# A change to a kernel

A Trainium2 kernel in raw Bass. Each change is traced through the code before it is run; then its result is given, and at the end why.

## The inputs

From the reference program:

~~~python
D_MODEL = 1024
BATCH = 1
SEQ = 512
DEPTH = 2
N_EVEN = (DEPTH + 1) // 2
N_ODD = DEPTH // 2
EPS = 1e-6
GDN_HEADS = D_MODEL // 256
GDN_DK = 128
GDN_DV = 128
GDN_CONV = 4
GDN_CHUNK = 64
SB_HEADS = D_MODEL // 128
SB_DH = 64
SB_BLOCK = 128
RET_HEADS = D_MODEL // 256
RET_DK = 256
RET_DV = 512
RET_CHUNK = 128
ROPE_BASE = 10000.0
FFN_HIDDEN = ((8 * D_MODEL // 3 + 255) // 256) * 256
GDN_QK = GDN_HEADS * GDN_DK
GDN_VW = GDN_HEADS * GDN_DV
SB_W = SB_HEADS * SB_DH
HYB_SPLITS = (GDN_QK, GDN_QK, GDN_VW, GDN_VW, GDN_HEADS, GDN_HEADS, SB_W, SB_W, SB_W)
HYB_IN = sum(HYB_SPLITS)
CONV_CH = 2 * GDN_QK + GDN_VW
MIX_W = GDN_VW + SB_W
RET_QK = RET_HEADS * RET_DK
RET_VW = RET_HEADS * RET_DV
RET_SPLITS = (RET_QK, RET_QK, RET_VW, RET_VW)
RET_IN = sum(RET_SPLITS)
HEAD_DIM = 64
MOBA_HEADS = 8
MOBA_BLOCK = 256
MOBA_TOPK = 3
MOBA_QCHUNK = 16
DIFF_HEADS = 4
DIFF_HEAD_DIM = 64
DIL_HEADS = 8
DIL_CONFIGS = ((128, 1), (512, 4), (2048, 16))
DIL_BLOCK = 128
def setup_inputs(seed=0):
    out = dict(first_inputs(seed))
    for name, value in second_inputs(seed + 1).items():
        if name != "x":
            out[name + "_2"] = value
    return out
def setup_inputs(seed=0):
    import zlib
    import numpy as np
    out = dict(_drawn_inputs(seed))
    spreads = {}
    factors = {'sb_q_norm': 5.977,
     'sb_k_norm': 6.518,
     'even_norm1_2': 3.061,
     'diff_subln_2': 4.568,
     'odd_norm1_2': 8.0,
     'mla_q_norm_2': 8.0,
     'mla_kv_norm_2': 8.0,
     'ffn_norm_2': 2.99,
     'ffn_conv_b_2': 4.285}
    for name, (base, spread) in spreads.items():
        noise = np.random.default_rng([zlib.crc32(name.encode()), seed]).standard_normal(out[name].shape)
        drawn = base * np.exp(spread * noise) if base else spread * noise
        out[name] = __import__('jax').numpy.asarray(drawn.astype(out[name].dtype))
    for name, factor in factors.items():
        out[name] = (out[name] * factor).astype(out[name].dtype)
    return out
~~~

## The kernel

This version passes the check below. Parts that the changes do not touch are left out, as marked.

~~~python
from contextlib import ExitStack
import numpy as np
import concourse.bass as bass
from concourse import mybir
F32 = mybir.dt.float32
F32R = mybir.dt.float32r
ALU = mybir.AluOpType
ACT = mybir.ActivationFunctionType
P = 128
T = 512
NEG = -1.0e30
ADD, SUB, MUL, MAX, MIN = ALU.add, ALU.subtract, ALU.mult, ALU.max, ALU.min
# ... lines 13 to 22 left out
MOD = {"nm0": 0, "nf0": 24, "nm1": 48, "nf1": 72}
# ... lines 24 to 53 left out
    def up(self, signal, *event, by=1):
        sem = SHARED.get(signal, signal)
        self.n[sem] = self.n.get(sem, 0) + by
        if self.sems is None:
            assert self.events.setdefault(signal, (self.who, {}))[0] == self.who, signal
            assert event not in self.events[signal][1], (signal, event)
            self.events[signal][1][event] = self.n[sem]
            return None, by
        return self.sems[sem], by
# ... lines 63 to 67 left out
    def wait_ge(self, signal, *event):
        if self.sems is None:
            return
        sem, count = SHARED.get(signal, signal), self.events[signal][1][event]
        if self.passed.get(sem, 0) < count:
            self.passed[sem] = count
            self.e.wait_ge(self.sems[sem], count)
class Memory:
# ... lines 76 to 85 left out
        with nc.sbuf_tensor("Rf", [P, 16 * T], F32) as self.Rf:
            pass
        self.R = sb("R", 16 * T, F32R)
        with nc.sbuf_tensor("E", [P, 6 * T], F32) as self.E:
            pass
        self.R2 = sb("R2", 6 * T, F32R)
        self.cols = sb("cols", NCOL)
        self.cst = sb("cst", len(CONST) * P)
        self.eps = sb("eps", 2)
        self.mod = sb("mod", 96)
        self.acol = sb("acol", 16)
        self.csil = sb("csil", 8)
        self.sacc = sb("sacc", T)
        self.rs = sb("rs", T)
        self.crow = sb("tmp", 2 * T)
        self.tmp = [self.crow[:, i * T:(i + 1) * T] for i in range(2)]
        self.ada = [sb(f"ada{i}", 256)[:, :] for i in range(2)]
        self.FN = 11040 + 2 * P
        self.F = sb("F", self.FN)
        self.ps = [ctx.enter_context(nc.psum_tensor(f"ps{i}", [P, T], F32)) for i in range(8)]
        self.plan = slab_order()
        self.at = {(name, j): n for n, (name, j, _) in enumerate(self.plan)}
        n = len(HYBRID_SLABS) + 2
        self.slot = [i % 2 if i < n else (2, n % 2, (n + 1) % 2)[(i - n) % 3] for i in range(len(self.plan))]
        self.slot_before = [max((k for k in range(i) if self.slot[k] == self.slot[i]), default=None) for i in range(len(self.plan))]
    def k(self, name):
        i = CONST.index(name)
        return self.cst[:, i * P:(i + 1) * P]
    def col(self, name, i=0, n=1):
        return self.cols[:, COLS[name] + i:COLS[name] + i + n]
    def xc(self, n):
        return self.x[:, n * T:(n + 1) * T]
    def h(self, k):
        return self.hh[:, k * T:(k + 1) * T], self.hl[:, k * T:(k + 1) * T]
# ... lines 120 to 123 left out
    def f(self, at, n=T):
        assert at + n <= self.FN
        return self.F[:, at:at + n]
# ... lines 127 to 142 left out
def act_slab(e, s, m, n):
    if n >= len(m.plan):
        return
    size = m.plan[n][2]
    s.wait_ge(f"raw{m.slot[n]}", n)
    if n >= 2:
        s.wait_ge("tile", n - 2, "all")
    e.activation(m.whi[n % 2][:, 0:size], m.raw[m.slot[n]][:, 0:size], ACT.Copy).then_inc(*s.up("whi", n))
def dve_slab(e, s, m, n):
    if n >= len(m.plan):
        return
    size = m.plan[n][2]
    s.wait_ge(f"raw{m.slot[n]}", n)
    if n >= 2:
        s.wait_ge("tile", n - 2, "all")
    s.wait_ge("whi", n)
    e.tensor_tensor(m.wlo[n % 2][:, 0:size], m.raw[m.slot[n]][:, 0:size], m.whi[n % 2][:, 0:size].bitcast(F32), SUB).then_inc(*s.up("wlo", n))
def mm(e, out, l, r, start=True, stop=True):
    return e.matmul(out, l, r, start=start, stop=stop, skip_group_check=True)
# ... lines 162 to 169 left out
def pe_tiles(e, s, m, n, banks, src, ready):
    s.wait_ge("wlo", n)
    hi, lo = m.w(n)
# ... lines 173 to 186 left out
    elif func in (ACT.Silu, ACT.Gelu, ACT.Sigmoid):
        s.table = str(func)
    return func
def run(steps):
    for _ in steps:
        pass
def next_gain(m, st, n):
    return m.col(NEXT[st], n) if st in NEXT else m.acol[:, n:n + 1]
FOLDED = ("s1", "even", "c0", "odd")
def act_x(e, s, m, st, n):
    x = m.xc(n)
    if st is None:
        s.wait_ge(f"x_in{n}", n)
    else:
        s.wait_ge("x", st, n)
    if n == 0:
        e.activation(m.sacc[:, :], x, ACT.Square).then_inc(*s.up("sq", st, n))
    else:
        if n > 2:
            s.wait_ge("sacc", st, n - 2)
        e.activation(m.tmp[(n + 1) % 2], x, ACT.Square).then_inc(*s.up("sq", st, n))
    if st in NEXT or st in MODULATED:
        if st in MODULATED:
            s.wait_ge("acol", MODULATED[st], 1)
        e.activation(m.h(n)[0], x, ACT.Copy, scale=next_gain(m, st, n)).then_inc(*s.up("h_hi", st, n))
def pool_x(e, s, m, st, n):
    if 0 < n < (8 if st in FOLDED else 6):
        s.wait_ge("sq", st, n)
        if n > 1:
            s.wait_ge("sacc", st, n - 1)
        e.tensor_tensor(m.sacc[:, :], m.sacc[:, :], m.tmp[(n + 1) % 2], ADD).then_inc(*s.up("sacc", st, n))
def dve_x(e, s, m, st, n):
    if st in NEXT or st in MODULATED:
        s.wait_ge("h_hi", st, n)
        s.wait_ge("x", st, n)
        hi, lo = m.h(n)
        e.scalar_tensor_tensor(out=lo, in0=m.xc(n), scalar=next_gain(m, st, n), in1=hi.bitcast(F32), op0=MUL, op1=SUB).then_inc(*s.up("h_lo", st, n))
def pe_squares(e, s, m, st, bank):
    if st in FOLDED:
        s.wait_ge("sacc", st, 7)
        mm(e, m.ps[bank][:, :], m.k("ones"), m.sacc[:, :]).then_inc(*s.up("squares", st))
        return
    s.wait_ge("sacc", st, 5)
    mm(e, m.ps[bank][:, :], m.k("ones"), m.sacc[:, :], True, False)
    s.wait_ge("sq", st, 6)
    mm(e, m.ps[bank][:, :], m.k("ones"), m.tmp[1], False, False)
    s.wait_ge("sq", st, 7)
    mm(e, m.ps[bank][:, :], m.k("ones"), m.tmp[0], False, True).then_inc(*s.up("squares", st))
# ... lines 235 to 239 left out
    e.activation(out, ps, table(e, s, ACT.Ln), scale=scale, bias=m.eps[:, 0:1]).then_inc(*s.up(signal + "_ln", *event))
    s.wait_ge(signal + "_ln", *event)
    e.activation(out, out, table(e, s, ACT.Exp), scale=-0.5).then_inc(*s.up(signal, *event))
def act_rs(e, s, m, st, bank):
    table(e, s, ACT.Ln)
    s.wait_ge("squares", st)
    act_rsqrt(e, s, m, m.rs[:, :], m.ps[bank][:, :], 1.0 / 1024, "rs", st)
# ... lines 247 to 250 left out
    at, a = MOD[gain], m.acol[:, 0:8]
    s.wait_ge("mod", *MOD_ALL[gain])
    e.tensor_scalar(a, m.mod[:, at + 8:at + 16], 1.0, None, ADD).then_inc(*s.up("acol", gain, 0))
    s.wait_ge("acol", gain, 0)
    e.tensor_tensor(a, a, m.cols[:, COLS[gain]:COLS[gain] + 8], MUL).then_inc(*s.up("acol", gain, 1))
    s.wait_ge("acol", gain, 1)
def dve_shift_sums(e, s, m, st, n):
    at = MOD[MODULATED[st]]
# ... lines 259 to 268 left out
def pe_first_slab(e, s, m, st, n):
    s.wait_ge("wlo", n)
    hi, lo = m.w(n)
# ... lines 272 to 287 left out
def norm_slot(m, gain, n):
    return m.f(m.FN - T * (n % NORM_SLOTS[gain] + 1))
def dve_norm(e, s, m, st):
    gain = MODULATED[st]
    at, c = MOD[gain], m.acol[:, 8:10]
    slot = lambda n: norm_slot(m, gain, n)
# ... lines 294 to 296 left out
    for n in range(9):
        if n < 8:
            if n >= 6:
                s.wait_ge("h_lo_pool" if n % 2 else "h_hi", gain, n - 6)
            e.scalar_tensor_tensor(out=slot(n), in0=m.xc(n), scalar=m.acol[:, n:n + 1], in1=m.rs[:, :], op0=MUL, op1=MUL).then_inc(*s.up("normed", gain, n))
        if n and (n - 1) % 2 == 0:
            hi, lo = m.h(n - 1)
            s.wait_ge("h_hi", gain, n - 1)
            e.scalar_tensor_tensor(out=lo, in0=slot(n - 1), scalar=m.mod[:, at + n - 1:at + n], in1=hi.bitcast(F32), op0=ADD, op1=SUB).then_inc(*s.up("h_lo", gain, n - 1))
def act_norm(e, s, m, st, first):
    gain = MODULATED[st]
    at = MOD[gain]
    for n in range(8):
        a, hi, b = norm_slot(m, gain, n), m.h(n)[0], m.mod[:, at + n:at + n + 1]
        s.wait_ge("normed", gain, n)
        if n < 7:
            s.wait_ge("first_k", st, n)
        else:
            s.wait_ge("tile", first, "all")
        e.activation(hi, a, ACT.Identity, bias=b).then_inc(*s.up("h_hi", gain, n))
        if n % 2:
            s.wait_ge("h_hi", gain, n)
            e.activation(a, a, ACT.Identity, bias=b).then_inc(*s.up("h_sum", gain, n))
def pool_norm(e, s, m, gain):
    for n in range(1, 8, 2):
        a, (hi, lo) = norm_slot(m, gain, n), m.h(n)
        s.wait_ge("h_sum", gain, n)
# ... lines 324 to 343 stand in the diff
        t = mm(e, m.ps[bank][:, c:c + 1], m.ada[acc][:, c * P:(c + 1) * P], m.k("ones")[:, 0:1])
    t.then_inc(*s.up("ada_sum", *key))
def dve_ada_bias(e, s, m, col, n, bank, signal, key):
    s.wait_ge(signal, *key)
# ... lines 348 to 366 stand in the diff
def act_start(e, s, m):
    e.dma_start(m.cols[:, :], m.dram["cols"]).then_inc(*s.dma("cols"))
    for n in range(4):
        e.dma_start(m.xc(n), m.dram["x"][n]).then_inc(*s.dma(f"x_in{n}", n))
    s.wait_ge("cols")
# ... lines 372 to 486 stand in the diff
T1, T2, CS, GS, TOEP = 6144, 7168, 8192, 9216, 0
ADA_F = [(0, j) for j in range(20, 24)] + [(1, j) for j in range(24)]
MOD_GATE = {"hyb": ("h", 23), "s0": ("f", 3), "ret": ("f", 27), "s1": ("f", 27)}
MODULATED = {"hyb": "nf0", "s0": "nm1", "ret": "nf1"}
NORM_SLOTS = {"nm0": 4, "nf0": 6, "nm1": 6, "nf1": 6}
MOD_ALL = {"nf0": ("h", 39), "nm1": ("f", 27), "nf1": ("f", 27)}
def dve_residual(e, s, m, st, slab, c, n, bank, gate, event):
    s.wait_ge("tile", slab, c)
    if gate is not None:
        s.wait_ge("mod", *MOD_GATE[st])
    x, ps = m.xc(n), m.ps[bank][:, :]
    if gate is None:
        e.tensor_tensor(x, ps, x, ADD).then_inc(*s.up("x", *event))
    else:
        e.scalar_tensor_tensor(out=x, in0=ps, scalar=m.mod[:, gate + n:gate + n + 1], in1=x, op0=MUL, op1=ADD).then_inc(*s.up("x", *event))
def pe_ffn(e, s, m, st):
    name, l, conv = FFN[st]
    prev = {"s0": "hyb", "s1": "ret"}.get(st)
    ready = h_ready(s, {"s0": "nf0", "s1": "nf1", "c0": "even", "c1": "odd"}[st])
    for half in range(2):
# ... lines 507 to 527 left out
        for n in range(8):
            slab = m.at[f"{name}out{half}", n]
            if n == 0 and half == 0:
                if conv:
                    s.wait_ge("rs", "even" if st == "c0" else "odd")
# ... lines 533 to 539 left out
def act_ffn(e, s, m, st):
    name, l, conv = FFN[st]
    for half in range(2):
        for j in range(11):
            u = 11 * half + j
            n = m.at[name + "in", u]
            if conv or u:
                act_slab(e, s, m, n + 1)
            if st == "s0" and u == 1:
                s.wait_ge("crow_in")
                e.activation(m.crow[:, :], m.crow[:, :], table(e, s, ACT.Silu)).then_inc(*s.up("crow"))
            if conv and u == 0:
                act_rs(e, s, m, "even" if st == "c0" else "odd", 4)
# ... lines 553 to 561 stand in the diff
def act_ffn_unit(e, s, m, st, u):
    name, l, conv = FFN[st]
    n, j, b = m.at[name + "in", u], u % 11, 2 * (u % 2)
    a = m.f(T1 + T * (u % 2))
    if conv:
        s.wait_ge("conv", st, u)
        if u >= 2:
            s.wait_ge("gated", st, u - 2)
        e.activation(a, m.f(CS + T * (u % 2)), table(e, s, ACT.Gelu)).then_inc(*s.up("gate", st, u))
    else:
        if u >= 2:
            s.wait_ge("gated", st, u - 2)
        if u == 0:
            s.wait_ge("first_gate", st)
            e.activation(a, a, table(e, s, ACT.Silu), bias=m.acol[:, 8:9]).then_inc(*s.up("gate", st, u))
        else:
            s.wait_ge("tile", n, 0)
            e.activation(a, m.ps[b][:, :], table(e, s, ACT.Silu)).then_inc(*s.up("gate", st, u))
    s.wait_ge("gated", st, u)
    if u >= 11:
        s.wait_ge("tile", m.at[name + "out0", 7], "all")
    e.activation(m.o(j)[0], m.f(T2 + T * (u % 2)), ACT.Copy).then_inc(*s.up("gated_hi", st, u))
def dve_ffn(e, s, m, st):
    name, l, conv = FFN[st]
    for half in range(2):
        for j in range(11):
# ... lines 588 to 595 left out
            else:
                dve_slab(e, s, m, n + 1)
                dve_norm(e, s, m, {"s0": "hyb", "s1": "ret"}[st])
                dve_first_unit(e, s, m, st, n)
            if j:
                dve_ffn_unit(e, s, m, st, u - 1)
            if st == "s1" and u == 5:
# ... lines 603 to 608 stand in the diff
            if half and st in MODULATED:
                if n == 0:
# ... lines 611 to 617 stand in the diff
    dve_x(e, s, m, st, 7)
def dve_first_unit(e, s, m, st, n):
    s.wait_ge("tile", n, "all")
    for bank, at, signal in ((0, T1, "first_gate"), (1, T2, "first_up")):
        e.tensor_tensor(m.f(at), m.ps[bank][:, :], m.rs[:, :], MUL).then_inc(*s.up(signal, st))
def dve_ffn_unit(e, s, m, st, u):
    name, l, conv = FFN[st]
    n, b = m.at[name + "in", u], 2 * (u % 2)
    a, out = m.f(T1 + T * (u % 2)), m.f(T2 + T * (u % 2))
    if conv:
# ... lines 628 to 630 left out
        s.wait_ge("rs", "even" if st == "c0" else "odd")
        if u >= 2:
            s.wait_ge("conv", st, u - 2)
        e.tensor_tensor(g, m.ps[b][:, :], m.rs[:, :], MUL).then_inc(*s.up("gate_g", st, u))
        s.wait_ge("gate_g", st, u)
        if u >= 2:
            s.wait_ge("gate", st, u - 2)
        e.tensor_scalar(c, g, w[2], m.col(f"fcb{l}", u), MUL, ADD).then_inc(*s.up("conv_k", st, u, 0))
        for k in (1, 2):
# ... lines 640 to 645 stand in the diff
        s.wait_ge("gate", st, u)
        e.scalar_tensor_tensor(out=out, in0=out, scalar=m.acol[:, 9:10], in1=a, op0=ADD, op1=MUL).then_inc(*s.up("gated", st, u))
        return
    else:
        s.wait_ge("gate", st, u)
    s.wait_ge("tile", n, "all")
    if u >= 2:
        s.wait_ge("gated_hi", st, u - 2)
        s.wait_ge("gated_lo", st, u - 2)
    e.tensor_tensor(out, m.ps[b + 1][:, :], a, MUL).then_inc(*s.up("gated", st, u))
def pool_ffn(e, s, m, st):
    name, l, conv = FFN[st]
    for u in range(22):
# ... lines 659 to 665 stand in the diff
        s.wait_ge("gated_hi", st, u)
        hi, lo = m.o(u % 11)
        e.tensor_tensor(lo, m.f(T2 + T * (u % 2)), hi.bitcast(F32), SUB).then_inc(*s.up("gated_lo", st, u))
        if st == "s1" and u == 6:
            s.wait_ge("bias_row", 1)
            e.dma_start(m.dram["toep"], m.f(TOEP + 1280, 640)[0:20, :].unsqueeze(1).to_broadcast([20, P, 640])).then_inc(*s.dma("toep"))
    for n in range(8):
        pool_x(e, s, m, st, n)
def sp_ffn(e, s, m, st):
    name = FFN[st][0]
    first = m.at[name + "in", 0]
# ... lines 677 to 685 left out
def dve_ffn_ada(e, s, m, st, n):
# ... lines 687 to 690 left out
    at = 48 * l + 2 * j
    s.wait_ge("crow")
    s.wait_ge(f"ada_in{i % 3}", i)
    for c in range(2):
        w = m.f(2048 * (i % 3) + 1024 * c, 1024)
        e.tensor_tensor_reduce(out=w, in0=w, in1=m.crow[:, :], scale=1.0, scalar=0.0, op0=MUL, op1=ADD,
                               accum_out=m.mod[:, at + c:at + c + 1]).then_inc(*s.up("ada_dot", i, c))
    s.wait_ge("ada_dot", i, 1)
    e.tensor_tensor(m.mod[:, at:at + 2], m.mod[:, at:at + 2], m.col("adab", at, 2), ADD).then_inc(*s.up("mod", "f", i))
# ... lines 700 to 714 left out
        run(pe_tiles(e, s, m, m.at[name, j], [mix_bank(st, j, c) for c in range(2)], m.o, ready))
# ... lines 716 to 727 left out
        if st in MODULATED and not half:
# ... lines 729 to 733 left out
        if st in MODULATED and not half and j == 3:
# ... lines 735 to 738 left out
        if not half and not (st in MODULATED and j == 2):
# ... lines 740 to 744 left out
def act_between(e, s, m, st, first):
    act_slab(e, s, m, first + 1)
    act_rs(e, s, m, st, 3)
    if st == "hyb":
        e.dma_start(m.crow[:, :], m.dram["crow"].to_broadcast([P, 1024])).then_inc(*s.dma("crow_in"))
    act_norm(e, s, m, st, first)
R_COS, R_SIN, R_DM, R_Q, R_M1, R_M2, R_O, R_V, R_A = 0, 512, 1024, 1536, 3584, 4096, 4608, 6656, 8704
# ... lines 752 to 755 left out
def pe_tok(e, s, m, n, banks, free, first=0, width=256):
    s.wait_ge("wlo", n)
    hi, lo = m.w(n)
    kc = hi.shape[1]
    for t in range(4):
        free(t)
        for k in range(kc):
            h = [a[:, t * P:(t + 1) * P] for a in m.h(k)]
            i = mm3_left(e, m.ps[banks[t]][:, 0:width], *h, hi[:, k, first:first + width], lo[:, k, first:first + width], k == 0, k == kc - 1)
        i.then_inc(*s.up("tile", n, t))
# ... lines 766 to 777 stand in the diff
        i.then_inc(*s.up("tile", n, t))
    s.also("tile", n, "all")
def pe_ret(e, s, m):
    ready = h_ready(s, "nm1")
    for h in range(4):
        qk = [m.at["retqk", 2 * h + n] for n in range(2)]
        for n in range(2):
# ... lines 785 to 793 left out
            run(pe_tiles(e, s, m, qk[n], (b, b + 1), m.h, ready))
        def v_free(t):
            if h == 2:
                s.wait_ge("x", "ret", "half", 4 + t)
            elif h and t:
                s.wait_ge("g", "ret", 4 * h - 4 + t)
# ... lines 800 to 812 stand in the diff
                s.wait_ge("a", h, c)
                s.wait_ge(V_BY[c % 2], "ret", h, c)
                t = mm(e, m.ps[d][:, c * P:], v[:, c, d * P:(d + 1) * P], m.f(R_AS[c], T - c * P), c == 0, c == 3)
            t.then_inc(*s.up("pv", h, d))
        for j in range(2):
            b = 4 + 2 * j
            run(pe_tiles(e, s, m, m.at["retg", 2 * h + j], (b, b + 1), m.h, ready))
            if j == 0:
                s.wait_ge("o_acc", h, 3)
                s.wait_ge("g", "ret", 4 * h)
                mm(e, m.ps[4][:, :], m.k("ones"), m.f(R_M1)).then_inc(*s.up("o_sq", h))
# ... lines 824 to 902 left out
            e.tensor_tensor(m1, p1, cos, MUL).then_inc(*s.up("rot_mul", h, n, 0))
            s.wait_ge("tile", i, 1)
            e.tensor_tensor(m2, p2, sin, MUL).then_inc(*s.up("rot_mul", h, n, 1))
            if h:
                s.wait_ge("scores", h - 1, 3)
            e.tensor_tensor(x2, p1, sin, MUL).then_inc(*s.up("rot_mul", h, n, 2))
            s.wait_ge("rot", h, 2 * n)
            e.tensor_tensor(m1, p2, cos, MUL).then_inc(*s.up("rot_mul", h, n, 3))
# ... lines 911 to 935 left out
            e.tensor_tensor(o, o, m2, MUL).then_inc(*s.up("on", "ret", 4 * h + d))
        if h % 2:
            dve_mix_out(e, s, m, "ret", f"reto{h // 2}", *(() if h == 3 else ("half",)))
def pool_ret(e, s, m):
# ... lines 940 to 943 left out
    for h in range(4):
# ... lines 945 to 952 left out
            e.tensor_tensor(x1, m1, m2, SUB).then_inc(*s.up("rot", h, 2 * n))
            s.wait_ge("rot_mul", h, n, 3)
            e.tensor_tensor(x2, x2, m1, ADD).then_inc(*s.up("rot", h, 2 * n + 1))
# ... lines 956 to 960 left out
        for d in range(4):
            hi, lo = m.o(4 * (h % 2) + d)
# ... lines 963 to 974 left out
A_PT, A_V, A_BIAS, A_QK = 3840, 5952, 8000, 9024
# ... lines 976 to 978 left out
        self.key, self.slot, self.stat, self.place, self.pt, self.second = key, slot, stat, place, pt, second
        self.slot_before, self.pt_before, self.turn, self.turned_with = slot_before, pt_before, turn, turned_with
    def p(self, m, c=None):
        at = self.slot * 1280
# ... lines 983 to 985 left out
    def st(self, m, i, c=None):
        at = A_ST + 16 * self.stat + 4 * i
        return m.f(at, 4) if c is None else m.f(at + c, 1)
def pe_pair_scores(e, s, m, groups, a, free=lambda bank: None):
# ... lines 990 to 1016 left out
    e.activation(g.p(m, c), g.p(m, c), table(e, s, ACT.Exp), bias=g.st(m, 1, c), accum_out=g.st(m, 2, c)).then_inc(*s.up("pexp", *g.key, c))
# ... lines 1018 to 1025 left out
def pe_turn(e, s, m, groups, before=lambda g, c: None):
# ... lines 1027 to 1033 left out
def turns_out(s, groups):
    def free(bank):
# ... lines 1036 to 1040 left out
def values_out(s, st):
    def free(bank):
        if bank in TOK_BANKS:
# ... lines 1044 to 1090 left out
    key = lambda i: (st, i) if i >= 0 else None
# ... lines 1092 to 1105 left out
def pe_h64(e, s, m, st):
    qk, v, bias, follow, prev = H64[st]
    ready = h_ready(s, prev)
    values = m.f(A_V, 2048).rearrange("p (c n) -> p c n", c=4)
    for what, i in h64_order():
# ... lines 1111 to 1136 left out
def act_h64(e, s, m, st):
    qk, v, bias, follow, prev = H64[st]
    values = m.f(A_V, 2048).rearrange("p (c n) -> p c n", c=4)
    for what, i in h64_order():
# ... lines 1141 to 1172 left out
def dve_h64(e, s, m, st):
    qk, v, bias, follow, prev = H64[st]
    values = m.f(A_V, 2048).rearrange("p (c n) -> p c n", c=4)
    for what, i in h64_order():
# ... lines 1177 to 1204 left out
def pool_h64(e, s, m, st):
    bias = H64[st][2]
# ... lines 1207 to 1213 left out
def sp_h64(e, s, m, st):
    qk, v, bias, follow, prev = H64[st]
    for what, i in h64_order():
        if what in ("qk", "v", "next"):
# ... lines 1218 to 1220 left out
def diff_group(h, n):
    key = lambda i, k: ("diff", i, k) if i >= 0 else None
    if n:
        slot, last = 2, key(h - 1, 0)
    else:
        slot, last = h % 2, key(h - 2, 0)
# ... lines 1227 to 1239 left out
    values = m.f(A_V, 2048).rearrange("p (c n) -> p c n", c=4)
    first = pe_out_first(e, s, m, "even", "eveno", even_ready(s), lambda n: s.wait_ge("qk", "diff", 3, n))
# ... lines 1242 to 1244 left out
    for what, i in diff_order():
# ... lines 1246 to 1283 left out
        slab, c = m.at[name + "0", n // 4], n % 4
# ... lines 1285 to 1289 left out
        hi, lo = m.w(slab)
# ... lines 1291 to 1300 left out
    slab = m.at[name + "1", 0]
    s.wait_ge("wlo", slab)
    hi, lo = m.w(slab)
# ... lines 1304 to 1310 left out
    slab = m.at[name + "1", 1]
    s.wait_ge("wlo", slab)
    hi, lo = m.w(slab)
# ... lines 1314 to 1329 left out
    slabs = m.at[name + "1", 0], m.at[name + "1", 1]
# ... lines 1331 to 1340 left out
    for half in range(2):
# ... lines 1342 to 1353 left out
    values = m.f(A_V, 2048).rearrange("p (c n) -> p c n", c=4)
# ... lines 1355 to 1357 left out
    for what, i in diff_order():
# ... lines 1359 to 1385 left out
    values = m.f(A_V, 2048).rearrange("p (c n) -> p c n", c=4)
# ... lines 1387 to 1396 left out
    for what, i in diff_order():
# ... lines 1398 to 1459 left out
    hi, lo = m.o(4 + h)
# ... lines 1461 to 1463 left out
    for what, i in diff_order():
        if what in ("qk", "v"):
# ... lines 1466 to 1469 left out
    key = lambda i: ("mla", i) if i >= 0 else ("odd", 8 + i)
# ... lines 1471 to 1499 left out
    first = pe_out_first(e, s, m, "odd", "oddo", odd_ready(s), lambda n: s.wait_ge("mv", 1, n))
# ... lines 1501 to 1544 left out
    free = turns_out(s, mla_pair(0) if p else ())
# ... lines 1546 to 1571 left out
        banks, turn, keys = (0, 1, 2), 3, (4, 5)
    else:
        s.wait_ge("mv", 0, 3)
        banks, turn, keys = (0, 1, 7), 2, (4, 3)
# ... lines 1576 to 1582 left out
    hi, lo = m.w(kv)
# ... lines 1584 to 1596 left out
        elif b in (0, 1):
# ... lines 1598 to 1706 left out
    half = lambda n: dve_out_half(e, s, m, "odd", "oddo", n)
# ... lines 1708 to 1764 left out
DELTA = [(2, 3), (4, 7)]
# ... lines 1766 to 1845 left out
ADA_BATCH = 4
# ... lines 1847 to 1873 left out
    at, order, slabs, before, held, last = dict.fromkeys(chains, 0), [], [], {}, False, None
# ... lines 1875 to 1924 left out
def pe_gdn_pre(e, s, m, h):
    ready, banks, u = h_ready(s, "nm0"), DELTA[h % 2], gdn_u(m, h)
# ... lines 1927 to 1978 left out
        e.tensor_scalar(out, a, w, None, MUL).then_inc(*s.up("conv", h, i, 0))
    else:
        s.wait_ge("conv", h, i, k - 1)
        e.scalar_tensor_tensor(out=out[:, k:], in0=a[:, 0:T - k], scalar=w, in1=out[:, k:], op0=MUL, op1=ADD).then_inc(*s.up("conv", h, i, k))
# ... lines 1983 to 2005 left out
def gate(m, name):
# ... lines 2007 to 2014 left out
    run(pe_tiles(e, s, m, n, (0,), m.h, h_ready(s, "nm0")))
# ... lines 2016 to 2089 left out
def pe_gdn_head(e, s, m, h):
    qT, kT, vT, sg = gdn_bufs(m, h)
    tmp, kbT, qdT, kbg, kdec, vb, M1, dec = gdn_u(m, h)
    S, vn, ident = M1[:, 0:P], [M1[:, P:2 * P], M1[:, 2 * P:3 * P]], m.k("ident")
# ... lines 2094 to 2135 left out
        half = lambda ap, n: ap.rearrange("p (b two s) -> p b two s", two=2, s=1 << v)[:, :, n, :]
# ... lines 2137 to 2184 left out
def act_gdn_head(e, s, m, h):
    qT, kT, vT, sg = gdn_bufs(m, h)
    tmp, kbT, qdT, kbg, kdec, vb, M1, dec = gdn_u(m, h)
# ... lines 2188 to 2229 left out
def dve_gdn_head(e, s, m, h):
    qT, kT, vT, sg = gdn_bufs(m, h)
    tmp, kbT, qdT, kbg, kdec, vb, M1, dec = gdn_u(m, h)
    S = M1[:, 0:P]
# ... lines 2234 to 2311 left out
def pool_gdn_head(e, s, m, h):
    qT, kT = gdn_bufs(m, h)[0:2]
    tmp, kbT, M1 = [gdn_u(m, h)[i] for i in (0, 1, 6)]
# ... lines 2315 to 2335 left out
    e.tensor_tensor(m.o(h)[1], qT, m.o(h)[0].bitcast(F32), SUB).then_inc(*s.up("o_lo", "hyb", h))
# ... lines 2337 to 2346 left out
def act_gdn(e, s, m, first):
    return delta_chain(first, lambda h: act_gdn_pre(e, s, m, h), lambda h: act_gdn_head(e, s, m, h))
def dve_gdn(e, s, m, first):
# ... lines 2350 to 2355 stand in the diff
def sp_gdn(e, s, m, first):
    return delta_chain(first, lambda h: sp_gdn_pre(e, s, m, h), lambda h: steps(HEAD_STEPS))
PRE_STEPS, HEAD_STEPS, STICK_STEPS, HEADS_STEPS = 9 + 9 + 5, 11 + 24 + 2 + 15 + 5, 2 * 4 + 4 * 15, 8 * 12
ADA_STEPS = 24 // ADA_BATCH * (ADA_BATCH + 1)
def stick_values(m):
    return m.f(H_V, 2048).rearrange("p (c n) -> p c n", c=4)
def stick_z(m, c=None):
    return m.E[:, H_Z:H_Z + 1280] if c is None else m.E[:, H_Z + SOFF[c]:H_Z + SOFF[c] + T - c * P]
def stick_sp(m, c=None):
    return m.E[:, H_SP:H_SP + 1280] if c is None else m.E[:, H_SP + SOFF[c]:H_SP + SOFF[c] + T - c * P]
def pe_stick(e, s, m):
    ready = h_ready(s, "nm0")
    for j in range(2):
        n = m.at["sbv", j]
        pe_dense_free(s, m, n)
        def free(t):
# ... lines 2372 to 2505 left out
def dve_stick_heads(e, s, m):
    for p in range(4):
        for hh in range(2):
# ... lines 2509 to 2530 left out
            hi, lo = m.o(4 + p)
# ... lines 2532 to 2546 left out
def pe_ada_chain(e, s, m):
    for j in range(16, 40, ADA_BATCH):
# ... lines 2549 to 2554 left out
        t.then_inc(*s.up("ada_sum", "h", last))
        yield
def ada_sum(m, j):
    return m.ada[j // 2 % 2][:, P * (j % 2):P * (j % 2) + P]
def dve_ada_chain(e, s, m):
    for j in range(16, 40, ADA_BATCH):
        yield from steps(ADA_BATCH)
        dve_ada_bias(e, s, m, j, ADA_BATCH, 6, "ada_sum", ("h", j + ADA_BATCH - 1))
        yield
def pool_ada_chain(e, s, m):
    w = m.Rf[:, 4 * T:6 * T].rearrange("p (k n) -> p k n", k=8)
    for j in range(16, 40):
        a = ada_sum(m, j)
        s.wait_ge("ada_in", j)
        e.tensor_tensor(w, w, m.csil[:, :].unsqueeze(2).to_broadcast([P, 8, P]), MUL).then_inc(*s.up("ada_h", "h", j, 0))
        for i, n in ((1, 4), (2, 2)):
# ... lines 2571 to 2584 stand in the diff
        if j < 39:
            s.wait_ge("ada_h", "h", j, 7)
            sp_ada(e, s, m, j + 1)
        if (j + 1) % ADA_BATCH == 0:
            yield
def sp_ada(e, s, m, j):
    e.dma_start(m.Rf[:, 4 * T:6 * T], m.dram["ada0h"][j - 16]).then_inc(*s.dma("ada_in", j))
# ... lines 2592 to 2597 left out
def pe_out_chain(e, s, m):
    for j in range(2):
# ... lines 2600 to 2602 left out
        hi, lo = m.w(slab)
# ... lines 2604 to 2635 left out
def pe_hyb_last(e, s, m):
# ... lines 2637 to 2639 left out
    hi, lo = m.w(slab)
# ... lines 2641 to 2651 left out
    hi, lo = m.w(slab)
# ... lines 2653 to 2657 left out
def dve_hyb_last(e, s, m):
    slabs = m.at["hybo1", 0], m.at["hybo1", 1]
# ... lines 2660 to 2899 left out
def slabs(W, order, width):
    K = W.shape[0]
    kc = K // P
    w = W.reshape(kc, P, W.shape[1])
    return np.stack([np.ascontiguousarray(w[:, :, o].transpose(1, 0, 2)).reshape(P, kc * len(o)) for o in order])
def half_slabs(W, order):
    return np.concatenate([slabs(W[512 * n:512 * n + 512], [o], 512) for o in order for n in range(2)])
def layout(a):
    r = np.arange
    two = lambda x, y, n=P: np.concatenate([r(x, x + n), r(y, y + n)])
# ... lines 2910 to 2916 stand in the diff
    o["ada0h"] = slabs(a["ada_w"][0][:, 2048:5120], run(3072, 128), 128)
    w = a["hyb_w_in"][0]
    o["ab"] = slabs(np.pad(w[:, 2048:2056], ((0, 0), (0, 120))), [r(128)], 128)
    o["gdn"] = slabs(w, [x for h in range(4) for x in (two(128 * h, 512 + 128 * h), two(1024 + 128 * h, 1536 + 128 * h))], 256)
    o["sbqk"] = slabs(w, [two(2056 + 128 * p, 2568 + 128 * p) for p in range(4)], 256)
    o["sbv"] = slabs(w, run(512, 256, 3080), 256)
    w = a["hyb_w_out"][0].reshape(8, P, 1024)
# ... lines 2924 to 2962 left out
    cols = {"nm0": c8(a["norm_mix"][0]), "nm1": c8(a["norm_mix"][1]), "nf0": c8(a["norm_ffn"][0]), "nf1": c8(a["norm_ffn"][1]),
# ... lines 2964 to 2988 left out
~~~

## The check

Each version is built for the chip and then run in the instruction-level simulator with its race detector on. The run must end, and the outputs must be finite and agree with the reference within bounds. A version can fail by a data race, a semaphore race, a deadlock, NaN or inf, wrong values, a read of memory that it has not written, or a refusal by the build. The simulator fills memory that was never written with NaN and refuses most reads of bytes that still belong to an earlier tile. The race detector takes semaphore waits and drains, with what follows from them, as order. Queue order serves between TensorE's matmuls and transposes, except in the row-tile case below; on another engine it does not order a compute instruction's write after an earlier compute instruction's read, whatever the distance. It also counts as data races, when nothing orders them, two engines on one PSUM bank and 32-partition quadrant, reads included; two matmuls from different row tiles of one tiling mode into one bank and quadrant; and two Pool instructions in which different Q7 cores both read or both write the same 16 partitions, the cores being counted from each operand's start partition. A wait on an engine's compute instruction covers its earlier compute instructions. Most reads of SBUF or PSUM bytes last written under another tensor's name are refused, padding included.

## Change 1, to the kernel above

~~~diff
--- before.py
+++ after.py
@@ -324,20 +324,8 @@
         e.tensor_tensor(lo, a, hi.bitcast(F32), SUB).then_inc(*s.up("h_lo_pool", gain, n))
 def h_ready(s, gain):
     def ready(k):
-        s.wait_ge("h_lo_pool" if gain in MOD and k % 2 else "h_lo", gain, k)
+        s.wait_ge("h_lo_pool" if gain in MODULATED.values() and k % 2 else "h_lo", gain, k)
     return ready
-def dve_ada(e, s, m, w, acc, key):
-    w = w.rearrange("p (k n) -> p k n", k=8)
-    a = m.ada[acc][:, 0:w.shape[2]]
-    for k in range(8):
-        if k:
-            s.wait_ge("ada_k", *key, k - 1)
-            e.scalar_tensor_tensor(out=a, in0=w[:, k, :], scalar=m.csil[:, k:k + 1], in1=a, op0=MUL, op1=ADD).then_inc(*s.up("ada_k", *key, k))
-        else:
-            s.wait_ge("csil")
-            e.tensor_scalar(a, w[:, 0, :], m.csil[:, 0:1], None, MUL).then_inc(*s.up("ada_k", *key, 0))
-        if k == 3:
-            yield
 def pe_ada(e, s, m, acc, n, bank, key, done="ada_k"):
     s.wait_ge(done, *key, 7)
     for c in range(n):
@@ -348,19 +336,26 @@
     e.tensor_tensor(m.mod[:, col:col + n], m.ps[bank][:, 0:n], m.col("adab", col, n), ADD).then_inc(*s.up("mod", *key))
 FIRST = (0, 4, 1, 5, 2, 6, 3, 7)
 ROW = 8192
+HALVES = (0, 64)
 def first_slab(m, j):
     if j < 4:
         a = m.f(2048 * j, 2048)
     else:
         a = m.E[:, 0:2048] if j == 4 else m.Rf[:, 2048 * (j - 5):2048 * (j - 4)]
     return a
+def silu_row(m):
+    return m.f(ROW, 1024)
+def first_x(m, n, tiles=1):
+    at = (12 + n % 4) * T
+    return m.Rf[:, at:at + tiles * T]
 def first_row(m, i):
-    return m.f(ROW + 256 * (i % 2), 256)[0:1, :]
+    at = 2048 + 256 * (i % 2)
+    return m.E[:, at:at + 256]
 def sp_start(e, s, m):
     for n in range(4, 8):
         e.dma_start(m.xc(n), m.dram["x"][n]).then_inc(*s.dma(f"x_in{n}", n))
     for j in FIRST:
-        if j == 3:
+        if j == 1:
             sp_slab(e, s, m, 0)
         e.dma_start(first_slab(m, j), m.dram["ada0"][j]).then_inc(*s.dma(f"first{j}"))
     sp_slab(e, s, m, 1)
@@ -372,115 +367,124 @@
     s.wait_ge("eps")
     e.activation(m.csil[:, :], m.col("c", 0, 8), table(e, s, ACT.Silu)).then_inc(*s.up("csil"))
     for n in range(8):
-        act_x(e, s, m, None, n)
+        s.wait_ge(f"x_in{n}", n)
+        if n > 2:
+            s.wait_ge("first_sum", n - 2)
+        e.activation(m.tmp[(n + 1) % 2] if n else m.sacc[:, :], m.xc(n), ACT.Square).then_inc(*s.up("sq", None, n))
+        if n == 5:
+            for c in range(2):
+                s.wait_ge("silu_mm", c)
+                e.activation(silu_row(m)[:, c * T:(c + 1) * T], m.ps[c][:, :], ACT.Copy).then_inc(*s.up("silu_row", c))
     act_row(e, s, m, 0)
-    act_rs(e, s, m, None, 0)
-    act_row(e, s, m, 1)
+    act_rs(e, s, m, None, 7)
+    act_slab(e, s, m, 0)
     act_start_norm(e, s, m, 0)
-    act_row(e, s, m, 2)
-    act_start_norm(e, s, m, 1)
-    act_slab(e, s, m, 0)
-    act_start_norm(e, s, m, 2)
-    act_row(e, s, m, 3)
-    act_start_norm(e, s, m, 3)
+    for i in range(1, 4):
+        act_row(e, s, m, i)
+        act_start_norm(e, s, m, i)
 def act_row(e, s, m, i):
     s.wait_ge("mod_mm", i)
     if i >= 2:
         s.wait_ge("mod_turn", i - 2)
-    e.activation(first_row(m, i), m.ps[1 + i % 2][0:1, 0:256], ACT.Copy).then_inc(*s.up("mod_row", i))
+    e.activation(first_row(m, i), m.ps[2 + i % 2][:, 0:256], ACT.Copy).then_inc(*s.up("mod_row", i))
 def act_start_norm(e, s, m, i):
-    for n in (2 * i, 2 * i + 1):
-        a, hi, b = norm_slot(m, "nm0", n), m.h(n)[0], m.mod[:, n:n + 1]
-        s.wait_ge("normed", "nm0", n)
-        e.activation(hi, a, ACT.Identity, bias=b).then_inc(*s.up("h_hi", "nm0", n))
-        if n % 2:
-            s.wait_ge("h_hi", "nm0", n)
-            e.activation(a, a, ACT.Identity, bias=b).then_inc(*s.up("h_sum", "nm0", n))
-def dve_start(e, s, m):
-    s.wait_ge("cols")
-    for what in ("scale 0", "scale 1", "norm 0", "scale 2", "norm 1", "norm 2", "slab 0", "low 2", "scale 3", "norm 3"):
-        what, i = what.split()
-        i = int(i)
-        if what == "slab":
-            dve_slab(e, s, m, 0)
-        elif what == "scale":
-            s.wait_ge(f"first{4 + i}")
-            if i >= 2:
-                s.wait_ge("ada_sum", "first", i - 2)
-            run(dve_ada(e, s, m, first_slab(m, 4 + i), i % 2, ("first", i)))
-        elif what == "norm":
-            dve_start_norm(e, s, m, i)
-            if i != 2:
-                dve_start_low(e, s, m, i)
-        else:
-            dve_start_low(e, s, m, i)
-def dve_start_norm(e, s, m, i):
-    slot = lambda n: norm_slot(m, "nm0", n)
-    at, a = 2 * i, m.acol[:, 2 * i:2 * i + 2]
-    dve_ada_bias(e, s, m, 8 + at, 2, 3 + i % 2, "ada_sum", ("first", i))
-    s.wait_ge("mod_turn", i)
-    e.tensor_tensor(m.mod[:, at:at + 2], m.ps[5 + i % 2][:, 0:2], m.col("adab", at, 2), ADD).then_inc(*s.up("mod", "shift", i))
-    s.wait_ge("mod", "first", i)
-    e.scalar_tensor_tensor(out=a, in0=m.mod[:, 8 + at:10 + at], scalar=1.0, in1=m.col("nm0", at, 2), op0=ADD, op1=MUL).then_inc(*s.up("acol", "nm0", i))
+    s.wait_ge("normed", "nm0", i)
     s.wait_ge("acol", "nm0", i)
     s.wait_ge("mod", "shift", i)
+    for n in (2 * i, 2 * i + 1):
+        hi, x = m.h(n)[0], first_x(m, n)
+        a, b = m.acol[:, n:n + 1], m.mod[:, n:n + 1]
+        e.activation(hi, x, ACT.Identity, scale=a, bias=b).then_inc(*s.up("h_hi", "nm0", n))
+        if n >= 4:
+            s.wait_ge("h_lo", "nm0", n - 4)
+        e.activation(norm_slot(m, "nm0", n), x, ACT.Identity, scale=a, bias=b).then_inc(*s.up("h_sum", "nm0", n))
+def dve_start(e, s, m):
+    for n in range(1, 8):
+        s.wait_ge("sq", None, n)
+        if n > 1:
+            s.wait_ge("first_sum", n - 1)
+        e.tensor_tensor(m.sacc[:, :], m.sacc[:, :], m.tmp[(n + 1) % 2], ADD).then_inc(*s.up("first_sum", n))
+    s.wait_ge("cols")
+    dve_start_scale(e, s, m, 0)
+    dve_start_x(e, s, m, 0)
+    dve_slab(e, s, m, 0)
+    dve_start_low(e, s, m, 0)
+    dve_start_x(e, s, m, 1)
+    for i in range(1, 4):
+        dve_start_scale(e, s, m, i)
+        if i < 3:
+            dve_start_x(e, s, m, i + 1)
+        dve_start_low(e, s, m, i)
+def dve_start_scale(e, s, m, i):
+    at, a = 2 * i, m.acol[:, 2 * i:2 * i + 2]
+    scale, shift = m.mod[:, 8 + at:10 + at], m.mod[:, at:at + 2]
+    s.wait_ge(f"first{4 + i}")
+    s.wait_ge("silu_row", 1)
+    for c in range(2):
+        w = first_slab(m, 4 + i)[:, 1024 * c:1024 * c + 1024]
+        e.tensor_tensor_reduce(out=w, in0=w, in1=silu_row(m), scale=1.0, scalar=0.0, op0=MUL, op1=ADD,
+                               accum_out=m.mod[:, 8 + at + c:9 + at + c]).then_inc(*s.up("first_dot", i, c))
+    s.wait_ge("first_dot", i, 1)
+    e.tensor_tensor(scale, scale, m.col("adab", 8 + at, 2), ADD).then_inc(*s.up("mod", "first", i))
+    s.wait_ge("mod", "first", i)
+    e.scalar_tensor_tensor(out=a, in0=scale, scalar=1.0, in1=m.col("nm0", at, 2), op0=ADD, op1=MUL).then_inc(*s.up("acol", "nm0", i))
+    s.wait_ge("mod_turn", i)
+    e.tensor_tensor(shift, m.ps[5 + i % 2][:, 0:2], m.col("adab", at, 2), ADD).then_inc(*s.up("mod", "shift", i))
+def dve_start_x(e, s, m, i):
+    two = lambda a: a.rearrange("p (k n) -> p k n", k=2)
+    for n in (2 * i, 2 * i + 1):
+        s.wait_ge(f"x_in{n}", n)
     s.wait_ge("rs", None)
-    for n in (at, at + 1):
-        s.wait_ge(f"x_in{n}", n)
-        if i >= 2:
-            s.wait_ge("h_hi", "nm0", n - 4)
-            if n % 2:
-                s.wait_ge("h_lo_pool", "nm0", n - 4)
-        e.scalar_tensor_tensor(out=slot(n), in0=m.xc(n), scalar=m.acol[:, n:n + 1], in1=m.rs[:, :], op0=MUL, op1=MUL).then_inc(*s.up("normed", "nm0", n))
+    if i >= 2:
+        s.wait_ge("h_sum", "nm0", 2 * i - 3)
+    e.tensor_tensor(two(first_x(m, 2 * i, 2)), two(m.x[:, 2 * i * T:(2 * i + 2) * T]), m.rs[:, :].unsqueeze(1).to_broadcast([P, 2, T]), MUL).then_inc(*s.up("normed", "nm0", i))
 def dve_start_low(e, s, m, i):
-    at = 2 * i
-    s.wait_ge("h_hi", "nm0", at)
-    hi, lo = m.h(at)
-    e.scalar_tensor_tensor(out=lo, in0=norm_slot(m, "nm0", at), scalar=m.mod[:, at:at + 1], in1=hi.bitcast(F32), op0=ADD, op1=SUB).then_inc(*s.up("h_lo", "nm0", at))
+    for n in (2 * i, 2 * i + 1):
+        hi, lo = m.h(n)
+        s.wait_ge("h_sum", "nm0", n)
+        e.tensor_tensor(lo, norm_slot(m, "nm0", n), hi.bitcast(F32), SUB).then_inc(*s.up("h_lo", "nm0", n))
 def pool_start(e, s, m):
     e.dma_start(m.cst[:, :], m.dram["const"]).then_inc(*s.dma("const"))
     e.memset(m.eps[:, 0:1], 1.0e-6)
     e.memset(m.eps[:, 1:2], 1.0).then_inc(*s.up("eps"))
-    for n in range(8):
-        pool_x(e, s, m, None, n)
-    pool_norm(e, s, m, "nm0")
 def pe_start(e, s, m):
     s.wait_ge("const")
     s.wait_ge("csil")
-    for what in ("shift 0", "squares 0", "shift 1", "scale 0", "turn 0", "shift 2", "scale 1", "turn 1", "scale 2", "turn 2",
-                 "shift 3"):
-        what, i = what.split()
-        i = int(i)
-        if what == "squares":
-            pe_squares(e, s, m, None, 0)
-        elif what == "shift":
-            s.wait_ge(f"first{i}")
-            if i >= 2:
-                s.wait_ge("mod_row", i - 2)
-            w = first_slab(m, i).rearrange("p (k n) -> p k n", k=8)
-            for k in range(8):
-                t = mm(e, m.ps[1 + i % 2][0:1, 0:256], m.csil[:, k:k + 1], w[:, k, :], k == 0, k == 7)
-            t.then_inc(*s.up("mod_mm", i))
-        elif what == "scale":
-            pe_start_scale(e, s, m, i)
-        else:
-            pe_start_turn(e, s, m, i)
-def pe_start_scale(e, s, m, i):
+    for k in range(8):
+        t = mm(e, m.ps[k // 4][:, P * (k % 4):P * (k % 4) + P], m.csil[:, k:k + 1].to_broadcast([P, P]), m.k("ident"))
+        if k % 4 == 3:
+            t.then_inc(*s.up("silu_mm", k // 4))
+    pe_start_shift(e, s, m, 0)
+    s.wait_ge("first_sum", 7)
+    mm(e, m.ps[7][:, :], m.k("ones"), m.sacc[:, :]).then_inc(*s.up("squares", None))
+    pe_start_turn(e, s, m, 0)
+    pe_start_shift(e, s, m, 1)
+    s.wait_ge("silu_row", 1)
+def pe_start_shift(e, s, m, i):
+    s.wait_ge(f"first{i}")
     if i >= 2:
-        s.wait_ge("mod", "first", i - 2)
-    pe_ada(e, s, m, i % 2, 2, 3 + i % 2, ("first", i))
+        s.wait_ge("mod_row", i - 2)
+    w = first_slab(m, i).rearrange("p (k n) -> p k n", k=8)
+    for k in range(4):
+        for n, at in enumerate(HALVES):
+            c = m.csil[:, 4 * n + k:4 * n + k + 1].to_broadcast([P, 64])
+            t = mm(e, m.ps[2 + i % 2][at:at + 64, 0:256], c, w[:, 4 * n + k, :], k == 0, k == 3)
+    t.then_inc(*s.up("mod_mm", i))
 def pe_start_turn(e, s, m, i):
     if i >= 2:
         s.wait_ge("mod", "shift", i - 2)
     s.wait_ge("mod_row", i)
     for c in range(2):
-        t = mm(e, m.ps[5 + i % 2][:, c:c + 1], first_row(m, i)[:, c * P:(c + 1) * P], m.k("ones")[0:1, 0:1])
+        for n, at in enumerate(HALVES):
+            row = slice(at, at + 1)
+            t = mm(e, m.ps[5 + i % 2][:, c:c + 1], first_row(m, i)[row, c * P:(c + 1) * P], m.k("ones")[row, 0:1], n == 0, n == 1)
     t.then_inc(*s.up("mod_turn", i))
 def pe_start_end(e, s, m, ready):
     def first_ready(k):
-        if k == 4:
-            pe_start_scale(e, s, m, 3)
-            pe_start_turn(e, s, m, 3)
+        if k and k % 2 == 0:
+            pe_start_turn(e, s, m, k // 2)
+            if k < 6:
+                pe_start_shift(e, s, m, k // 2 + 1)
         ready(k)
     return first_ready
 FFN = {"s0": ("fs0", 0, False), "s1": ("fs1", 1, False), "c0": ("fc0", 0, True), "c1": ("fc1", 1, True)}
@@ -553,9 +557,12 @@
             if j:
                 act_ffn_unit(e, s, m, st, u - 1)
             if j == 10:
+                if conv:
+                    act_slab(e, s, m, m.at[f"{name}out{half}", 0] + 1)
                 act_ffn_unit(e, s, m, st, u)
         for n in range(8):
-            act_slab(e, s, m, m.at[f"{name}out{half}", n] + 1)
+            if n or not conv:
+                act_slab(e, s, m, m.at[f"{name}out{half}", n] + 1)
             if half and n:
                 act_x(e, s, m, st, n - 1)
     act_x(e, s, m, st, 7)
@@ -603,6 +610,8 @@
                 dve_toeplitz(e, s, m)
             if j == 10:
                 dve_ffn_unit(e, s, m, st, u)
+                if conv:
+                    dve_slab(e, s, m, m.at[f"{name}out{half}", 0] + 1)
         for n in range(8):
             slab = m.at[f"{name}out{half}", n]
             dve_ffn_ada(e, s, m, st, slab)
@@ -611,7 +620,8 @@
                     dve_gain(e, s, m, MODULATED[st])
                 elif n == 7:
                     dve_shift_sums(e, s, m, st, slab + 1)
-            dve_slab(e, s, m, slab + 1)
+            if n or not conv:
+                dve_slab(e, s, m, slab + 1)
             if half and n:
                 dve_x(e, s, m, st, n - 1)
             dve_residual(e, s, m, st, slab, 0, n, 4 + n % 3, GATE[st], (st, n) if half else (st, "half", n))
@@ -640,6 +650,15 @@
             s.wait_ge("conv_k", st, u, k - 1)
             t = e.scalar_tensor_tensor(out=c[:, k:], in0=g[:, 0:T - k], scalar=w[2 - k], in1=c[:, k:], op0=MUL, op1=ADD)
             t.then_inc(*(s.up("conv_k", st, u, 1) if k == 1 else s.up("conv", st, u)))
+        if u % 11 == 10:
+            s.wait_ge("tile", n, "all")
+            s.wait_ge("gated_hi", st, u - 2)
+            s.wait_ge("gated_lo", st, u - 2)
+            e.tensor_tensor(out, m.ps[b + 1][:, :], m.rs[:, :], MUL).then_inc(*s.up("up_rs", st, u))
+            s.wait_ge("up_rs", st, u)
+            s.wait_ge("gate", st, u)
+            e.tensor_tensor(out, out, a, MUL).then_inc(*s.up("gated", st, u))
+            return
         s.wait_ge("gate_rs", st, u)
     elif u == 0:
         s.wait_ge("first_up", st)
@@ -659,7 +678,7 @@
         if st == "s1" and u == 0:
             e.dma_start(m.f(TOEP, 640)[0:34, :], m.dram["onehot"]).then_inc(*s.dma("onehot"))
             e.dma_start(m.f(TOEP + 640, 20)[0:34, :], m.dram["relb"]).then_inc(*s.dma("relb"))
-        if conv:
+        if conv and u % 11 < 10:
             a = m.f(T1 + T * (u % 2))
             s.wait_ge("gate", st, u)
             e.tensor_tensor(a, a, m.rs[:, :], MUL).then_inc(*s.up("gate_rs", st, u))
@@ -766,12 +785,14 @@
         if t < 3:
             yield
     s.also("tile", n, "all")
-def pe_tok_half(e, s, m, n, half, banks, free):
+def pe_tok_half(e, s, m, n, half, banks, free, between=lambda t: None):
     s.wait_ge("wlo", n)
     hi, lo = m.w(n)
     for t in range(4):
         if half == 0:
             free(t)
+        else:
+            between(t)
         for k in range(4):
             h = [a[:, t * P:(t + 1) * P] for a in m.h(4 * half + k)]
             i = mm3_left(e, m.ps[banks[t]][:, :], *h, hi[:, k, :], lo[:, k, :], half == 0 and k == 0, half == 1 and k == 3)
@@ -800,13 +821,16 @@
             elif h:
                 s.wait_ge("rs_o", "ret", h - 1)
         pe_tok_half(e, s, m, m.at["retv", 2 * h], 0, (4, 5, 6, 7), v_free)
-        s.wait_ge("rot", h, 3)
-        s.wait_ge("rot_mul", h, 1, 3)
-        for c in range(4):
-            for n in range(2):
-                t = mm(e, m.ps[c][:, 0:T - c * P], m.f(R_Q + T * (2 + n))[:, c * P:(c + 1) * P], m.f(R_Q + T * n)[:, c * P:], n == 0, n == 1)
-            t.then_inc(*s.up("scores", h, c))
-        pe_tok_half(e, s, m, m.at["retv", 2 * h + 1], 1, (4, 5, 6, 7), v_free)
+        def scores(t):
+            if t != (1 if h == 0 else 0):
+                return
+            s.wait_ge("rot", h, 3)
+            s.wait_ge("rot_mul", h, 1, 3)
+            for c in range(4):
+                for n in range(2):
+                    i = mm(e, m.ps[c][:, 0:T - c * P], m.f(R_Q + T * (2 + n))[:, c * P:(c + 1) * P], m.f(R_Q + T * n)[:, c * P:], n == 0, n == 1)
+                i.then_inc(*s.up("scores", h, c))
+        pe_tok_half(e, s, m, m.at["retv", 2 * h + 1], 1, (4, 5, 6, 7), v_free, scores)
         v = m.f(R_V, 2048).rearrange("p (c n) -> p c n", c=4)
         for d in range(4):
             for c in range(4):
@@ -2350,6 +2374,7 @@
     return delta_chain(first, lambda h: dve_gdn_pre(e, s, m, h), lambda h: dve_gdn_head(e, s, m, h))
 def pool_gdn(e, s, m, first):
     if first == 0:
+        s.wait_ge("mod_mm", 3)
         e.dma_start(m.f(H_LM, 7 * 64), m.dram["levels"]).then_inc(*s.dma("levels"))
         e.dma_start(m.f(H_MK), m.dram["stickmask"]).then_inc(*s.dma("stickmask"))
     return delta_chain(first, lambda h: steps(PRE_STEPS), lambda h: pool_gdn_head(e, s, m, h))
@@ -2571,14 +2596,14 @@
             s.wait_ge("ada_h", "h", j, i - 1)
             e.tensor_tensor(w[:, 0:n, :], w[:, 0:n, :], w[:, n:2 * n, :], ADD).then_inc(*s.up("ada_h", "h", j, i))
         s.wait_ge("ada_h", "h", j, 2)
-        s.wait_ge("ada_sum", *(("h", j // ADA_BATCH * ADA_BATCH - 1) if j >= 20 else ("first", 3)))
+        if j >= 20:
+            s.wait_ge("ada_sum", "h", j // ADA_BATCH * ADA_BATCH - 1)
         e.tensor_tensor(a, w[:, 0, :], w[:, 1, :], ADD).then_inc(*s.up("ada_h", "h", j, 7))
         yield
         if (j + 1) % ADA_BATCH == 0:
             yield
 def sp_ada_chain(e, s, m):
-    s.wait_ge("mod_mm", 3)
-    s.wait_ge("ada_k", "first", 3, 7)
+    s.wait_ge("first_dot", 3, 1)
     sp_ada(e, s, m, 16)
     for j in range(16, 40):
         yield
@@ -2910,7 +2935,8 @@
     run = lambda N, w, at=0: [r(at + i * w, at + i * w + w) for i in range(N // w)]
     o = {}
     o["x"] = a["x"][0].T.reshape(8, P, T)
-    o["ada0"] = slabs(a["ada_w"][0], run(2048, 256), 256)
+    w = a["ada_w"][0][:, 1024:2048].T.reshape(4, 2, P, 1024).transpose(0, 2, 1, 3).reshape(4, P, 2048)
+    o["ada0"] = np.concatenate([slabs(a["ada_w"][0], run(1024, 256), 256), w])
     w = a["ada_w"].transpose(0, 2, 1).reshape(2, 24, 2, P, 1024).transpose(0, 1, 3, 2, 4)
     o["adat"] = np.stack([w[l, j].reshape(P, 2048) for l, j in ADA_F])
     o["crow"] = a["c"].reshape(1, 1024)
~~~

### Trace

1. The hunks in order.
- `h_ready`: gain `nm0` now waits `h_lo` for every k; `dve_ada` goes, with its own `ada_k` signals.
- `HALVES = (0, 64)`; `silu_row` at F 8192..9215; `first_x` at Rf 12T..16T; `first_row` moves to E 2048..2559 on all partitions; slab 0's DMA is issued at j == 1.
- `act_start`: squares inline, `silu_row` copied from banks 0 and 1, `rs` from bank 7, `act_row` from banks 2 and 3.
- `act_start_norm` and `dve_start*`: new signals `first_sum`, `first_dot`, `normed` per pair, `h_sum` for every n.
- `pool_start` loses `pool_x` and `pool_norm`.
- `pe_start`: broadcast matmuls into banks 0 and 1; shift sums as two column halves in banks 2 and 3; the turn as two K=1 matmuls into banks 5 and 6.
- `act_ffn`: one slab per half moved earlier for conv stages; `dve_ffn`: the call moved out of the loop, VectorE's order unchanged.
- `dve_ffn_unit`, `pool_ffn`: units 10 and 21 apply `rs` on VectorE, signal `up_rs`.
- `pe_tok_half`, `pe_ret`: scores move inside the second half.
- `pool_gdn` waits `mod_mm 3`; the ada chains change their waits; `ada0[4:8]` is transposed.

2. Squares. ACT writes n=0 to `sacc`, n=1 to tmp[0], n=2 to tmp[1], n=3 to tmp[0]. Can n=3 overwrite tmp[0] before DVE reads it? `first_sum 1` is that read and `s.wait_ge("first_sum", n - 2)` holds n=3 behind it. n=7 waits `first_sum 5`, the last reader of tmp[0]. DVE's wait on `sq 1` covers `sq 0`. PE reads `sacc` after `first_sum 7`. Bank 7 is read by `act_rs` after `squares`.

3. `silu_row`. lhsT is `csil[:, k]` broadcast to [128,128], rhs is `ident`, so out[m, n] = csil[n, k]. Column 128·k+n of the row holds silu(c) at index 128·k+n, given the chunked layout that the old shift matmul relied on. Four single matmuls per bank each set start; each clears bits and leaves the data, and nothing accumulates. ACT reads bank c after `silu_mm c`. Bank 0 is read while PE may write bank 1, a different bank. F 8192..9215 lies above slab 3 (6144..8191). `norm_slot` for nm0 starts at 11296 − 4·512 = 9248, above 9215. Whether the builder takes a stride-0 stationary operand depends on code that is left out.

4. Scale dot. `w` = ada_w[0][:, 1024:2048].T reshaped (4,2,P,1024), so slab 4+i, half c, partition p is output column 1024+256i+128c+p over 1024 inputs. `accum_out` goes to mod column 8+2i+c, which matches chunk (1024+256i+128c)/128. DVE waits `first{4+i}` and `silu_row 1`. Slab 4 sits in E 0..2047 and slabs 5 to 7 in Rf 0..6143; `first_x` begins at 6144 and `first_row` at E 2048, so the ranges are disjoint.

5. Shift sums. For k=0: n=0 writes ps[2][0:64] with start, n=1 writes ps[2][64:128] with start. Do the two open groups clear each other? The Trainium skill, page "PSUM — Partial Sum Buffer", gives the zero region as the bank times the quadrants written. The first group owns quadrants 0 and 1, the second owns 2 and 3, so they are independent. Both use K=128 from partition 0, one row tile. Partition 0 ends with chunks 0..3 and partition 64 with chunks 4..7. All 128 partitions are written before `act_row` copies them. Shift 2 reuses bank 2 after `mod_row 0`, and `act_row 2` rewrites `first_row` after `mod_turn 0`.

6. The turn. Run `pe_start_turn` for i=0, c=0:
- n=0: `row = slice(0, 1)`, lhsT `first_row[0:1, 0:128]`, rhs `ones[0:1, 0:1]`, out `ps[5][:, 0:1]`, start.
- n=1: `row = slice(64, 65)`, lhsT `first_row[64:65, 0:128]`, rhs `ones[64:65, 0:1]`, out the same `ps[5][:, 0:1]`, accumulate.

The Trainium skill, page "TensorE: Matmul & The Clock Gate", takes the row tile from the partition where lhsT and rhs start, and says matmuls in distinct row groups run concurrently. Both matmuls have K=1 and M=128, one tiling mode, at row positions 0 and 64. Both write bank 5 on all four quadrants. Is anything between them? The inner loop `for n, at in enumerate(HALVES)` holds only `mm`. The waits `mod shift` and `mod_row` stand before the loops, and the single `then_inc` follows the last matmul. c=1 repeats the pair, and row tile 64 of c=0 is directly followed by row tile 0 of c=1 in the same bank. The check excludes row tiles from TensorE queue order and counts two such matmuls into one bank and quadrant as a race. The PSUM page also warns that different row tiles cannot share a bank at once. The old turn used partition 0 alone. This is a race on every schedule.

7. Is the turn reached? PE order: silu matmuls, shift 0, squares, turn 0. Shift 0 needs `first0`; squares needs `first_sum 7`, which needs `sq 7`. ACT reaches `sq 7` after `silu_mm 1`, and PE issues that with only `const` and `csil`. Turn 0 needs `mod_row 0`, which ACT issues after `mod_mm 0`. No cycle lies before turn 0.

8. Later start traffic. `act_start_norm i` waits `normed`, `acol` and `mod shift`. `dve_start_x 2` rewrites `first_x` 0 and 1 after `h_sum 1`, their last reader. `norm_slot` n=4 waits `h_lo 0`. `dve_start_low` waits `h_sum n`, which covers the earlier `h_hi n`. PE at k=2 issues turn 1 after `mod_row 1`, and shift 1 is already issued. At k=4, turn 2 waits `mod shift 0`. At k=6, turn 3 needs shift 3, which was issued at k=4. The final `silu_row 1` wait frees banks 0 and 1 for PE.

9. Removed waits. `pool_gdn` gains `mod_mm 3` before its DMAs into F; H_LM and H_MK are left out. `sp_ada` writes Rf 2048..3071, part of slab 6, after `first_dot 3 1`, which covers DVE's later reads of slab 6 (`acol` does not touch it). `m.ada` has no start-phase user left, so dropping `ada_sum first 3` removes no needed order.

10. FFN and retention. For u=10, `out` = up·rs·gate equals the old product; the write waits `gated_hi` and `gated_lo` of u−2, and Pool skips `gate_rs` for exactly these units. The scores now fall among the retv matmuls, in banks 0..3 against 4..7, so the open groups keep their bits. Their deadlock freedom depends on ACT and DVE lines that are left out.

11. Weighing. The certain fault is step 6: row tiles 0 and 64 write bank 5 back to back with no semaphore, early in the run, before the FFN and retention changes act. Only a build refusal of the broadcast stationary operand could come earlier, and no printed line shows one. The forecast is a data race in `pe_start_turn`.

Verdict before the run: it fails with a data race (chance of passing: 7 in 100).

### Result

The version failed with a data race.

~~~text
PsumBankConflict: PSUM bank conflict (core 0): PE WRITE(ps5) and the earlier PE WRITE(ps5) both use PSUM bank 5, partitions 0-31, and nothing orders them: the earlier instruction is PE instruction #18 and engine PE is only synchronized with PE instructions through #16. PSUM collision: two Tensor Engine matmuls from different row tiles (stationary operands at SBUF partitions 0 and 64, tiling mode 32x128) write the same PSUM bank quadrant (partitions 0-127 and 0-127) without ordering. The PE array runs different row tiles of one tiling mode concurrently; on trn2 this is NRT error 1004 (PSUM_COLLISION) at 4 or more fp32 columns per matmul and silently wrong sums at 1-2 columns.
Prior Instruction I-688 :  PE Matmult wait:S[s_mod_row]>=1 out=[dt.float32@ps5_set:[[512, 128], [1, 1]]] in=[dt.float32@cst_set+128:[[896, 1], [1, 1]], dt.float32@E_set+2048:[[3072, 1], [1, 128]]] start_tensor_calc=True stop_tensor_calc=False tile_size=(32, 128) tile_position=(0, 0) 
Current Instruction I-689 :  PE Matmult out=[dt.float32@ps5_set:[[512, 128], [1, 1]]] in=[dt.float32@cst_set+57472:[[896, 1], [1, 1]], dt.float32@E_set+198656:[[3072, 1], [1, 128]]] start_tensor_calc=False stop_tensor_calc=True tile_size=(32, 128) tile_position=(64, 0) 
~~~

## Trying a fix

Step 6 found this. I-688 and I-689 are its n=0 and n=1 matmuls at c=0: tile positions (0, 0) and (64, 0), both writing `ps5`. Selecting rows 0 and 64 through full-height `ident` columns puts both terms in one row tile, where queue order serves.

~~~diff
--- before.py
+++ after.py
@@ -477,6 +477,5 @@
     for c in range(2):
         for n, at in enumerate(HALVES):
-            row = slice(at, at + 1)
-            t = mm(e, m.ps[5 + i % 2][:, c:c + 1], first_row(m, i)[row, c * P:(c + 1) * P], m.k("ones")[row, 0:1], n == 0, n == 1)
+            t = mm(e, m.ps[5 + i % 2][:, c:c + 1], first_row(m, i)[:, c * P:(c + 1) * P], m.k("ident")[:, at:at + 1], n == 0, n == 1)
     t.then_inc(*s.up("mod_turn", i))
 def pe_start_end(e, s, m, ready):
~~~

Every turn matmul now has K=128 from partition 0, so no row tiles differ. `act_row` writes all 128 partitions of `first_row`, so the zeros of `ident` meet finite values and the sum is unchanged. The const wait covers `ident`, and the existing `mod_row` and `mod_turn` waits still bound the reads. The remaining risk is a hidden fault in the later start traffic, the FFN or the retention order, parts of which rest on left-out lines. Chance of passing: 77 in 100.

The patched version passed the check.

The run confirms the patched turn in the simulator; it was not run on a chip. The patch cures the fault and adds no wait. The turn now needs finite values on all 128 partitions of `first_row`. The shift sums use `HALVES` for output partitions only and need no mending. No run tested the FFN and retention hunks alone.

## Why change 1 failed

The rule that decides the case comes from the check: queue order serves between TensorE instructions except across row tiles, and two matmuls from different row tiles of one tiling mode may not write one bank and quadrant with nothing but queue order between them. The earlier turn read partition 0 alone, so both columns came from one row tile.

The fault is one that a chip has too: each matmul writes one fp32 column, and the message gives silently wrong sums for that width.

The trace in hindsight. Step 6 decided it, and its finding holds. Step 9 words one point wrongly: the reads of slab 6 belong to `first_dot 2`, which stands before `first_dot 3 1` and not later, and for that reason the wait covers them. The open doubt of steps 3 and 11, a build refusal of the stride-0 stationary operand, is settled: the build succeeded and the patched version keeps those matmuls. Steps 9 and 10 rested on left-out lines (H_LM, H_MK, the ACT and DVE retention code), and step 3 on the layout of `c`; the patched version keeps all of these unchanged and passed, which settles them for the simulator only.

To carry over. When a change makes small-K matmuls read operands sliced at different start partitions, such as 0 and 64, work out each row tile and check whether matmuls from two different row tiles write the same PSUM bank and quadrant with nothing but queue order between them.
